# Order of the first feed-forward weight loads on the sync queue, and the scratch buffer of the residual squares

A Trainium2 kernel in raw Bass, reviewed for correctness before it was run.

## The reference

~~~python
import math
import jax, jax.numpy as jnp
from jax import lax
import numpy as np
D_MODEL = 2048
BATCH = 1
SEQ = 256
DEPTH = 1
N_MEM = 256
EPS = 1e-6
DA_HEADS = 8
DA_QK_DIM = 64
DA_V_DIM = 2 * DA_QK_DIM
DA_ROT_DIM = DA_QK_DIM // 4
ROPE_THETA = 500000.0
Q_BLOCK = 128
RET_HEADS = 8
RET_QK_DIM = 64
RET_V_DIM = 128
RET_ROT_BASE = 10000.0
RET_CHUNK = 128
MEM_HEADS = 4
MEM_HEAD_DIM = 256
D_FF = 256 * (-(-(8 * D_MODEL) // (3 * 256)))
DA_Q_W = DA_HEADS * 2 * DA_QK_DIM
DA_K_W = DA_HEADS * 2 * DA_QK_DIM
DA_V_W = DA_HEADS * DA_V_DIM
RET_Q_W = RET_HEADS * RET_QK_DIM
RET_K_W = RET_HEADS * RET_QK_DIM
RET_V_W = RET_HEADS * RET_V_DIM
RET_G_W = RET_HEADS * RET_V_DIM
MEM_W = MEM_HEADS * MEM_HEAD_DIM
N_BRANCH = 3
GATE_W = N_BRANCH * D_MODEL
IN_SIZES = (DA_Q_W, DA_K_W, DA_V_W, RET_Q_W, RET_K_W, RET_V_W, RET_G_W, MEM_W, GATE_W)
IN_COLS = DA_Q_W + DA_K_W + DA_V_W + RET_Q_W + RET_K_W + RET_V_W + RET_G_W + MEM_W + GATE_W
kernel_name = 'hybrid_diffattn_retention_memxattn_swiglu'
def _rms_norm(x, g):
    xf = x.astype(jnp.float32)
    out = xf * lax.rsqrt(jnp.mean(xf * xf, axis=-1, keepdims=True) + EPS)
    return (out * g.astype(jnp.float32)).astype(x.dtype)
def _rope(x, positions, rot_dim, theta):
    half = rot_dim // 2
    inv_freq = theta ** (-jnp.arange(half, dtype=jnp.float32) * 2.0 / rot_dim)
    ang = positions.astype(jnp.float32)[..., None] * inv_freq
    cos = jnp.cos(ang)[:, :, None, :]
    sin = jnp.sin(ang)[:, :, None, :]
    xf = x.astype(jnp.float32)
    x1 = xf[..., :half]
    x2 = xf[..., half:rot_dim]
    out = jnp.concatenate([x1 * cos - x2 * sin, x2 * cos + x1 * sin, xf[..., rot_dim:]], axis=-1)
    return out.astype(x.dtype)
def _split_cols(t, sizes):
    outs, start = [], 0
    for s in sizes:
        outs.append(t[..., start:start + s])
        start += s
    return outs
def _diff_attention(q, k, v, q_g, k_g, lq1, lk1, lq2, lk2, subln_g, positions, lambda_init):
    B, S, _ = q.shape
    H, d, dv = DA_HEADS, DA_QK_DIM, DA_V_DIM
    q = _rms_norm(q.reshape(B, S, H * 2, d), q_g)
    k = _rms_norm(k.reshape(B, S, H * 2, d), k_g)
    q = _rope(q, positions, DA_ROT_DIM, ROPE_THETA).astype(jnp.float32)
    k = _rope(k, positions, DA_ROT_DIM, ROPE_THETA).astype(jnp.float32)
    v = v.reshape(B, S, H, dv).astype(jnp.float32)
    lam = (jnp.exp(jnp.sum(lq1.astype(jnp.float32) * lk1.astype(jnp.float32)))
           - jnp.exp(jnp.sum(lq2.astype(jnp.float32) * lk2.astype(jnp.float32))) + lambda_init)
    scale = d ** -0.5
    nb = S // Q_BLOCK
    qb = q.reshape(B, nb, Q_BLOCK, H, 2, d).transpose(1, 0, 3, 4, 2, 5)
    kh = k.reshape(B, S, H, 2, d).transpose(0, 2, 3, 1, 4)
    vh = v.transpose(0, 2, 1, 3)
    key_pos = jnp.arange(S)
    def attend_block(args):
        q_blk, blk = args
        s = jnp.einsum('bhmqd,bhmkd->bhmqk', q_blk, kh) * scale
        q_pos = blk * Q_BLOCK + jnp.arange(Q_BLOCK)
        causal = key_pos[None, :] <= q_pos[:, None]
        s = jnp.where(causal, s, -jnp.inf)
        p = jax.nn.softmax(s, axis=-1)
        a = p[:, :, 0] - lam * p[:, :, 1]
        return jnp.einsum('bhqk,bhkv->bhqv', a, vh)
    o = lax.map(attend_block, (qb, jnp.arange(nb)))
    o = o.transpose(1, 0, 3, 2, 4).reshape(B, S, H, dv)
    o = _rms_norm(o, subln_g) * (1.0 - lambda_init)
    return o.reshape(B, S, H * dv)
def _retention(q, k, v, g, norm_g, positions):
    B, S, _ = q.shape
    H, dk, dv, C = RET_HEADS, RET_QK_DIM, RET_V_DIM, RET_CHUNK
    q = _rope(q.reshape(B, S, H, dk), positions, dk, RET_ROT_BASE).astype(jnp.float32)
    k = _rope(k.reshape(B, S, H, dk), positions, dk, RET_ROT_BASE).astype(jnp.float32) * (dk ** -0.5)
    v = v.reshape(B, S, H, dv).astype(jnp.float32)
    log_gamma = jnp.log(1.0 - 2.0 ** (-5.0 - jnp.arange(H, dtype=jnp.float32)))
    idx = jnp.arange(C, dtype=jnp.float32)
    rel = idx[:, None] - idx[None, :]
    inner_decay = jnp.where(rel >= 0, jnp.exp(log_gamma[:, None, None] * jnp.maximum(rel, 0.0)), 0.0)
    query_decay = jnp.exp(log_gamma[:, None] * (idx + 1.0))
    key_decay = jnp.exp(log_gamma[:, None] * (C - 1.0 - idx))
    chunk_decay = jnp.exp(log_gamma * C)
    nc = S // C
    def to_chunks(t):
        return t.reshape(B, nc, C, H, t.shape[-1]).transpose(1, 0, 3, 2, 4)
    def step(state, inp):
        qc, kc, vc = inp
        scores = jnp.einsum('bhnd,bhmd->bhnm', qc, kc) * inner_decay
        o_in = jnp.einsum('bhnm,bhmv->bhnv', scores, vc)
        o_cross = jnp.einsum('bhnd,bhdv->bhnv', qc, state) * query_decay[:, :, None]
        state = state * chunk_decay[:, None, None] + jnp.einsum('bhmd,bhmv->bhdv', kc * key_decay[:, :, None], vc)
        return state, o_in + o_cross
    state0 = jnp.zeros((B, H, dk, dv), jnp.float32)
    _, o = lax.scan(step, state0, (to_chunks(q), to_chunks(k), to_chunks(v)))
    o = o.transpose(1, 0, 3, 2, 4).reshape(B, S, H, dv)
    o = _rms_norm(o, norm_g).reshape(B, S, H * dv)
    return jax.nn.silu(g.astype(jnp.float32)) * o
def _memory_attention(q, mem, mem_norm_g, w_mem_kv, q_g, k_g):
    B, S, _ = q.shape
    M = mem.shape[1]
    H, d = MEM_HEADS, MEM_HEAD_DIM
    m = _rms_norm(mem, mem_norm_g)
    kv = m @ w_mem_kv
    k, v = kv[..., :MEM_W], kv[..., MEM_W:]
    q = _rms_norm(q.reshape(B, S, H, d), q_g).astype(jnp.float32)
    k = _rms_norm(k.reshape(B, M, H, d), k_g).astype(jnp.float32)
    v = v.reshape(B, M, H, d).astype(jnp.float32)
    s = jnp.einsum('bshd,bmhd->bhsm', q, k) * (d ** -0.5)
    p = jax.nn.softmax(s, axis=-1)
    o = jnp.einsum('bhsm,bmhd->bshd', p, v)
    return o.reshape(B, S, H * d)
def setup_inputs(seed: int = 0) -> dict:
    key = jax.random.key(seed)
    ks = jax.random.split(key, 32)
    f32 = jnp.float32
    def w(k, shape, fan_in):
        return jax.random.normal(k, shape, f32) * (fan_in ** -0.5)
    def gain(k, shape):
        return 1.0 + 0.02 * jax.random.normal(k, shape, f32)
    L, D = DEPTH, D_MODEL
    return {
        'x': jax.random.normal(ks[0], (BATCH, SEQ, D), f32),
        'mem': jax.random.normal(ks[1], (BATCH, N_MEM, D), f32),
        'positions': jnp.broadcast_to(jnp.arange(SEQ, dtype=jnp.int32)[None, :], (BATCH, SEQ)),
        'attn_norm_g': gain(ks[2], (L, D)),
        'w_in': w(ks[3], (L, D, IN_COLS), D),
        'da_q_norm_g': gain(ks[4], (L, DA_QK_DIM)),
        'da_k_norm_g': gain(ks[5], (L, DA_QK_DIM)),
        'da_lambda_q1': 0.1 * jax.random.normal(ks[6], (L, DA_QK_DIM), f32),
        'da_lambda_k1': 0.1 * jax.random.normal(ks[7], (L, DA_QK_DIM), f32),
        'da_lambda_q2': 0.1 * jax.random.normal(ks[8], (L, DA_QK_DIM), f32),
        'da_lambda_k2': 0.1 * jax.random.normal(ks[9], (L, DA_QK_DIM), f32),
        'da_subln_g': gain(ks[10], (L, DA_V_DIM)),
        'ret_norm_g': gain(ks[11], (L, RET_V_DIM)),
        'mem_norm_g': gain(ks[12], (L, D)),
        'w_mem_kv': w(ks[13], (L, D, 2 * MEM_W), D),
        'mem_q_norm_g': gain(ks[14], (L, MEM_HEAD_DIM)),
        'mem_k_norm_g': gain(ks[15], (L, MEM_HEAD_DIM)),
        'w_o_da': w(ks[16], (L, DA_V_W, D), DA_V_W),
        'w_o_ret': w(ks[17], (L, RET_V_W, D), RET_V_W),
        'w_o_mem': w(ks[18], (L, MEM_W, D), MEM_W),
        'w_out': w(ks[19], (L, D, D), D),
        'ffn_norm_g': gain(ks[20], (L, D)),
        'w_ffn_gate': w(ks[21], (L, D, D_FF), D),
        'w_ffn_up': w(ks[22], (L, D, D_FF), D),
        'w_ffn_down': w(ks[23], (L, D_FF, D), D_FF),
    }
def reference(x, mem, positions, attn_norm_g, w_in, da_q_norm_g, da_k_norm_g,
              da_lambda_q1, da_lambda_k1, da_lambda_q2, da_lambda_k2, da_subln_g,
              ret_norm_g, mem_norm_g, w_mem_kv, mem_q_norm_g, mem_k_norm_g,
              w_o_da, w_o_ret, w_o_mem, w_out, ffn_norm_g, w_ffn_gate, w_ffn_up, w_ffn_down):
    for l in range(DEPTH):
        lambda_init = 0.8 - 0.6 * math.exp(-0.3 * l)
        h = _rms_norm(x, attn_norm_g[l])
        proj = h @ w_in[l]
        da_q, da_k, da_v, r_q, r_k, r_v, r_g, m_q, gates = _split_cols(proj, IN_SIZES)
        o_da = _diff_attention(da_q, da_k, da_v, da_q_norm_g[l], da_k_norm_g[l],
                               da_lambda_q1[l], da_lambda_k1[l], da_lambda_q2[l], da_lambda_k2[l],
                               da_subln_g[l], positions, lambda_init).astype(x.dtype)
        o_ret = _retention(r_q, r_k, r_v, r_g, ret_norm_g[l], positions).astype(x.dtype)
        o_mem = _memory_attention(m_q, mem, mem_norm_g[l], w_mem_kv[l],
                                  mem_q_norm_g[l], mem_k_norm_g[l]).astype(x.dtype)
        g_da, g_ret, g_mem = _split_cols(gates, (D_MODEL, D_MODEL, D_MODEL))
        merged = (jax.nn.sigmoid(g_da) * (o_da @ w_o_da[l])
                  + jax.nn.sigmoid(g_ret) * (o_ret @ w_o_ret[l])
                  + jax.nn.sigmoid(g_mem) * (o_mem @ w_o_mem[l]))
        x = x + merged @ w_out[l]
        hf = _rms_norm(x, ffn_norm_g[l])
        x = x + (jax.nn.silu(hf @ w_ffn_gate[l]) * (hf @ w_ffn_up[l])) @ w_ffn_down[l]
    return x
_drawn_inputs = setup_inputs
def setup_inputs(seed=0):
    import zlib
    import numpy as np
    out = dict(_drawn_inputs(seed))
    spreads = {}
    factors = {'attn_norm_g': 2.802,
     'da_q_norm_g': 7.353,
     'da_k_norm_g': 6.263,
     'da_lambda_q1': 5.128,
     'da_lambda_k2': 8.0,
     'da_subln_g': 5.853,
     'ret_norm_g': 8.0,
     'mem_norm_g': 8.0,
     'mem_q_norm_g': 8.0,
     'mem_k_norm_g': 8.0,
     'ffn_norm_g': 4.287}
    for name, (base, spread) in spreads.items():
        noise = np.random.default_rng([zlib.crc32(name.encode()), seed]).standard_normal(out[name].shape)
        drawn = base * np.exp(spread * noise) if base else spread * noise
        out[name] = __import__('jax').numpy.asarray(drawn.astype(out[name].dtype))
    for name, factor in factors.items():
        out[name] = (out[name] * factor).astype(out[name].dtype)
    return out
~~~

## The kernel before

This version passed the check below.

Parts that the change does not touch are left out, as marked.

~~~python
from contextlib import ExitStack
import numpy as np
import concourse.bass as bass
from concourse import mybir
F32 = mybir.dt.float32
F32R = mybir.dt.float32r
I32 = mybir.dt.int32
ALU = mybir.AluOpType
ACT = mybir.ActivationFunctionType
AX = mybir.AxisListType
P = 128
D = 2048
TB = 2
TOK = TB * P
NCOL = 512
KD = D // P
EPS = 1e-6
LAMBDA_INIT = 0.2
DA_H, DA_D, DA_V, DA_ROT = 8, 64, 128, 16
RT_H, RT_D, RT_V = 8, 64, 128
MEM_H, MEM_D = 4, 256
DA_THETA, RT_THETA = 500000.0, 10000.0
D_FF = 5632
NF = D_FF // NCOL
# ... lines 25 to 27 left out
GATE_DA, GATE_RT, GATE_MEM = GATE0, GATE0 + D, GATE0 + 2 * D
RING = 4
G_KV, G_MQ, G_PROJ, G_MB, G_DB, G_RB, G_OUT, G_F0, G_F = 0, 32, 48, 144, 192, 240, 288, 320, 336
U_KV, U_MQ, U_PROJ, U_MB, U_DB, U_RB, U_OUT, U_F0 = 0, 2, 3, 9, 13, 17, 19, 21
KPAIR = (6, 0, 1, 2, 7, 3, 4, 5)
UNIT_PART = (0, 1, 3, 5, 7, 8, 10, 12, 14, 15, 16, 17)
PARTS, UNITS, SLOTS, RAWS, SUMS, NS = 18, 12, 5, 5, 3, 6
ALIGN = 8
SUM_PART = (2, 4, 6, 9, 11, 13)
N0, S0W, S0T, S1W, S1T, S2W, S2T, N1, S3W, S3T, S4W, S4T, S5W, S5T, D0, D1, D2, D3 = range(PARTS)
RB_KIND = ("nnnSnSSn", "nnSnSnSn")
RB_K = ((0, 1, 2, 5, 3, 6, 7, 4), (0, 1, 5, 2, 6, 3, 7, 4))
RB_FAST, RB_Q0, RB_Q1 = 3, 5, 8
MEM_PIECES = ((0, 2), (2, 4), (4, 8), (8, 12), (12, 16))
NEG = -1.0e30
FAR = 3.0e7
TWO_PI = (6.28125, 0.0019350051879882812, 3.019916050173085e-07)
ROUND = 12582912.0
# ... lines 46 to 50 left out
def program(nc, x, mem, positions, w_in, da_q_norm_g, da_k_norm_g, da_lambda_q1, da_lambda_k1,
# ... lines 52 to 55 left out
    NROT = DA_ROT // 2 + RT_D // 2
    R1 = DA_ROT // 2
    with ExitStack() as ctx:
        def sb(name, shape, dt=F32):
            return ctx.enter_context(nc.sbuf_tensor(name, shape, dt))
        def sem(name):
            return ctx.enter_context(nc.semaphore(name))
# ... lines 63 to 94 left out
        with ExitStack() as mixers:
            def mixer(name, shape, dt=F32):
                return mixers.enter_context(nc.sbuf_tensor(name, shape, dt))
# ... lines 98 to 101 left out
            oT_lo = mixer("oT_lo", [P, KD, TOK], F32R)
            kvm = mixer("kvm", [P, TB, D])
            branch = {}
            for stage in range(2):
                with ExitStack() as overlay:
                    for t in range(TB):
                        for name, shape, dt in (("r_cmb", [P, 4, 4, P], F32R), ("r_sum", [P, 4, NCOL], F32R if stage else F32),
                                                ("r_hi", [P, 4, NCOL], F32R), ("r_act", [P, 2 * NCOL], F32)):
                            branch[stage, name, t] = overlay.enter_context(nc.sbuf_tensor(f"{name}{t}_{stage}", shape, dt))
# ... lines 111 to 125 left out
        with ExitStack() as ffn:
            tile = {name: ffn.enter_context(nc.sbuf_tensor(name, shape, dt)) for name, shape, dt in layout}
# ... lines 128 to 134 left out
        sums_rest = [rest[f"sum{n}"] for n in range(SUMS)]
        sq_flat, qn_flat, pm_flat = (a[:].rearrange(r) for a, r in (
            (sq, "p t k d -> p (t k d)"), (qn, "p t k d -> p (t k d)"), (pm, "p b c -> p (b c)")))
        qkT = sq_flat.rearrange("p (j c) -> p j c", j=2)
        pT = qn_flat[:, 0:768].rearrange("p (j c) -> p j c", j=2)
        osb = pm_flat[:, 0:512].rearrange("p (a c) -> p a c", a=2)
        ret_prod = pm_flat[:, 0:512].rearrange("p (n c) -> p n c", n=4)
        diff_prod = pm_flat[:, 768:1280].rearrange("p (n c) -> p n c", n=4)
        v_head = pm_flat[:, 768:1280].rearrange("p (k d) -> p k d", k=2)
        dec = pm_flat[:, 768:1280].rearrange("p (j c) -> p j c", j=2)
        tanh_g = qn[:, :, :, P:2 * P]
        lam_in = pm_flat[:, 0:256].rearrange("p (a b d) -> p a b d", a=2, b=2)
        lam_pr = pm_flat[:, 256:384].rearrange("p (b d) -> p b d", b=2)
        ang = pm_flat[:, 384:544].rearrange("p (k t n) -> p k t n", k=2, t=TB)
        turns = pm_flat[:, 544:704].rearrange("p (k t n) -> p k t n", k=2, t=TB)
        memT = proj[:, :, 2 * D:3 * D].rearrange("p t (k c) -> p t k c", c=TOK)
        xT = proj[:, :, 0:D].rearrange("p t (k c) -> p t k c", c=TOK)
# ... lines 152 to 157 left out
        acc = [ctx.enter_context(nc.psum_tensor(f"acc{i}", [P, TB, NCOL], F32)) for i in range(2)]
        at = ctx.enter_context(nc.psum_tensor("at", [P, 4, 512], F32))
# ... lines 160 to 169 left out
        zeroed, masks = sem("zeroed"), sem("masks")
        row_sq, row_sum, row_mean, row_root = sem("row_sq"), sem("row_sum"), sem("row_mean"), sem("row_root")
        row_half = sem("row_half")
        col_ps, col_hi, col_lo = sem("col_ps"), sem("col_hi"), sem("col_lo")
        setup_v, setup_a = sem("setup_v"), sem("setup_a")
        end_done, end_added = sem("end_done"), sem("end_added")
# ... lines 176 to 178 left out
        M = phase_sems("mem", "squared summed mean root normed values turned copied scored maxed negmax exped recip "
                              "weighed pT_ps pT ov hi lo".split())
        A = phase_sems("da", "squared summed mean root scaled gained rprod rot turned copied scored masked maxed "
                             "negmax exped recip lrecip second mixed pT_ps pT ov osq osum omean oroot onorm oT_ps "
                             "hi lo".split())
        R = phase_sems("ret", "decays tanh rprod rot turned copied scored weighed ov osq osum omean oroot onorm gmul "
# ... lines 185 to 207 left out
        def fast_index(r, pos):
            return r * RB_FAST + RB_KIND[r][:pos].count("S") if RB_KIND[r][pos] == "S" else None
        def branch_pair(y):
            r, n = divmod(y, 24)
# ... lines 212 to 217 left out
        def unit(f, u):
            return (f - 1) * UNITS + u
        def unit_part(g):
            f, u = divmod(g, UNITS)
            return part(f + 1, UNIT_PART[u])
        def tiles(w, row0, col0):
            return w[ds(row0, 2 * P), ds(col0, NCOL)].rearrange("(k p) n -> p k n", p=P)
        w_in2, w_kv2, w_out2 = w_in[0], w_mem_kv[0], w_out[0]
        w_g2, w_u2, w_d2 = w_ffn_gate[0], w_ffn_up[0], w_ffn_down[0]
        @block.sync
        def _(sp):
            def load(w, row0, col0, g, s):
                if not (isinstance(g, int) and g < RING):
                    sp.wait_ge(lo_done, g - RING + 1)
                sp.dma_start(raw[:, s % RING], tiles(w, row0, col0)).then_inc(loaded[s % RING], 16)
            def load_chunk(w, row0, col0, g, s, n=KD // 2):
                for k in range(n):
                    load(w, row0 + 2 * P * k, col0, g + k, s + k)
            def const(dst, src, done):
                sp.dma_start(dst, src).then_inc(done, 16)
            def transposed(dst, src, k0, k1, done):
                sp.dma_start(dst[:, k0 // 8, k0 % 8:(k1 - 1) % 8 + 1, :],
                             src[k0 * P:k1 * P, :].rearrange("(k p) c -> p k c", p=P)).then_inc(done, 16)
            def mem_piece(n):
                transposed(memT, mem_t, *MEM_PIECES[n], memT_in[n])
            def rows(c0, src, t, done):
                sp.dma_start(proj[:, t, c0:c0 + D], src[0, t * P:(t + 1) * P, :]).then_inc(done[t], 16)
            load(w_kv2, 0, 0, 0, 0)
            const(g_cols[:], norm_gains, gains_in)
            mem_piece(0)
            for g in range(1, 32):
                if g in (1, 2, 4, 5):
                    mem_piece((1, 2, 4, 5).index(g) + 1)
                if g in (8, 11):
                    rows(0, mem, (g - 8) // 3, mem_in)
                if g in (15, 19):
                    rows(D, x, (g - 15) // 4, x_in)
                if g in (21, 23, 24, 26):
                    n = (21, 23, 24, 26).index(g)
                    sp.wait_ge(row_sq, 2)
                    transposed(xT, x_t, 4 * n, 4 * n + 4, xT_in[n])
                load(w_kv2, 2 * P * (g % 8), (g // 8) * NCOL, g, g)
            for dst, src in ((g_da[:, 0], da_q_norm_g), (g_da[:, 1], da_k_norm_g), (g_mem[:, 0], mem_q_norm_g),
                             (g_mem[:, 1], mem_k_norm_g), (g_sub[:], da_subln_g), (g_ret[:], ret_norm_g),
                             (lam_in[:, 0, 0], da_lambda_q1), (lam_in[:, 0, 1], da_lambda_q2),
                             (lam_in[:, 1, 0], da_lambda_k1), (lam_in[:, 1, 1], da_lambda_k2), (sc[:], shape_consts)):
                const(dst, src[0].partition_broadcast(P), const_in)
            with nc.allow_non_contiguous_dma(reason="256 positions, once"):
                const(pos_i[:], positions[0].rearrange("(t p) -> p t", p=P), const_in)
            with sp.Fori(0, 2) as n:
                load_chunk(w_in2, 0, n * NCOL + MQ0, n * 8 + G_MQ, 0)
            with sp.Fori(0, 12) as n:
                load_chunk(w_in2, 0, n * NCOL, n * 8 + G_PROJ, 0)
            for gate, wo, g0 in ((GATE_MEM, w_o_mem, G_MB), (GATE_DA, w_o_da, G_DB)):
                with sp.Fori(1, 5) as n:
                    load_chunk(w_in2, 0, n * NCOL + (gate - NCOL), n * 12 + (g0 - 12), 0)
                    load_chunk(wo[0], 0, n * NCOL - NCOL, n * 12 + (g0 - 4), 8, 4)
            for r in range(2):
                for n in range(16):
                    load(w_in2, 2 * P * RB_K[r][n // 2], GATE_RT + (2 * r + n % 2) * NCOL, G_RB + 24 * r + n, n)
                for c in range(2):
                    load_chunk(w_o_ret[0], 0, (2 * r + c) * NCOL, G_RB + 24 * r + 16 + 4 * c, 0, 4)
            sp.wait_ge(r_used, 2 * RB_FAST)
            for t in range(TB):
                sp.dma_start(proj[:, t, 0:D], x[0, t * P:(t + 1) * P, :]).then_inc(x_again, 16)
            with sp.Fori(0, 4) as n:
                load_chunk(w_out2, 0, n * NCOL, n * 8 + G_OUT, 0)
            load_chunk(w_g2, 0, 0, G_F0, 0)
            load_chunk(w_u2, 0, 0, G_F0 + 8, 8)
            sp.wait_ge(row_sq, 4 + 8)
            def quad(f, u):
                g = unit(f, u)
                r = g % RAWS
                if g >= RAWS:
                    sp.wait_ge(part_done, unit_part(g - RAWS) + 1)
                elif g >= 3:
                    sp.wait_ge(pair_used, G_F0 + (16 if g == 4 else 0))
                if u < 8:
                    q = KPAIR[u]
                    sp.dma_start(f_raw[r][:, 1:3], tiles(w_g2, 2 * P * q, f * NCOL)).then_inc(f_loaded[r], 16)
                    sp.dma_start(f_raw[r][:, 0:4:3], tiles(w_u2, 2 * P * q, f * NCOL)).then_inc(f_loaded[r], 16)
                else:
                    for k in range(0, 4, 2):
                        sp.dma_start(f_raw[r][:, k:k + 2], tiles(w_d2, (f - 1) * NCOL + k * P, (u - 8) * NCOL)
                                     ).then_inc(f_loaded[r], 16)
            for f in range(1, NF):
                for u in range(UNITS):
                    quad(f, u)
            for n in range(4):
                r = unit(NF, n) % RAWS
                sp.wait_ge(part_done, unit_part(unit(NF, n) - RAWS) + 1)
                for k in range(0, 4, 2):
                    sp.dma_start(f_raw[r][:, k:k + 2], tiles(w_d2, (NF - 1) * NCOL + k * P, n * NCOL)
                                 ).then_inc(f_loaded[r], 16)
            for n in range(3):
                sp.wait_ge(end_added, n + 1)
                sp.dma_start(out[0].rearrange("(t p) n -> p t n", p=P)[:, :, n * NCOL:(n + 1) * NCOL],
                             proj[:, :, n * NCOL:(n + 1) * NCOL]).then_inc(out_done, 16)
            for t in range(TB):
                sp.wait_ge(end_added, 4 + t)
                sp.dma_start(out[0, t * P:(t + 1) * P, D - NCOL:D], proj[:, t, D - NCOL:D]).then_inc(out_done, 16)
            sp.wait_ge(out_done, 16 * 5)
        @block.gpsimd
        def _(pool):
            nc.gpsimd.memset(ident[:], 0.0).then_inc(zeroed, 1)
            nc.gpsimd.memset(mask[:], 0.0).then_inc(zeroed, 1)
            nc.gpsimd.memset(minus_half[:], -0.5).then_inc(zeroed, 1)
            nc.gpsimd.iota(rel[:], pattern=[[1, 256]], base=0, channel_multiplier=-1,
                           allow_small_or_imprecise_dtypes=True).then_inc(zeroed, 1)
            pool.wait_ge(zeroed, 4)
            nc.gpsimd.affine_select(out=ident[:], in_=ident[:], compare_op=ALU.not_equal, fill=1.0, base=0,
                                    pattern=[[-1, P]], channel_multiplier=1).then_inc(masks, 1)
            nc.gpsimd.affine_select(out=mask[:], in_=mask[:], compare_op=ALU.is_ge, fill=NEG, base=0,
                                    pattern=[[-1, P]], channel_multiplier=1).then_inc(masks, 1)
            nc.gpsimd.affine_select(out=rel[:], in_=rel[:], compare_op=ALU.is_ge, fill=FAR, base=0,
                                    pattern=[[1, 256]], channel_multiplier=-1).then_inc(masks, 1)
            def row_roots(k):
                for t in range(TB):
                    pool.wait_ge(row_mean, 2 * k + t + 1 if k < 2 else 5)
                    nc.gpsimd.tensor_tensor(row_rstd[:, k, t:t + 1], row_ms[:, k, t:t + 1], minus_half[:, 0:1],
                                            ALU.pow).then_inc(row_root, 1)
            def head_roots(ready, done, i, n):
                pool.wait_ge(ready, i + 1)
                nc.gpsimd.tensor_tensor(rstd[:, 0:n], ms[:, 0:n], minus_half[:, 0:n], ALU.pow).then_inc(done, 1)
            row_roots(0)
            row_roots(1)
            with pool.Fori(0, MEM_H) as i:
                head_roots(M["mean"], M["root"], i, 4)
            with pool.Fori(0, 4) as i:
                head_roots(A["mean"], A["root"], i, 16)
                head_roots(A["omean"], A["oroot"], i, 4)
            with pool.Fori(0, 4) as i:
                head_roots(R["omean"], R["oroot"], i, 4)
            row_roots(2)
            for n in range(4 * (NF - 1)):
                pool.wait_ge(down_out, n + 1)
                pool.dma_start(proj[:, :, (n % 4) * NCOL:(n % 4 + 1) * NCOL], down[n % 2][:],
                               accum_op=ALU.add).then_inc(down_added[n % 2], 16)
        @block.scalar
        def _(act):
            def high(g, s):
                act.wait_ge(loaded[s % RING],
                            (g // RING + 2) * 16 if isinstance(g, int) else g * 4 + (32 - 4 * (s % RING)))
                act.wait_ge(pair_used, g + 1)
                act.activation(w_hi[:, s % RING], raw[:, s % RING], ACT.Copy).then_inc(hi_done, 1)
            def row_squares(k, t, ready, c0):
                act.wait_ge(ready, 16)
                if k == 0:
                    act.wait_ge(col_lo, KD)
                else:
                    act.wait_ge(row_sq, t + 1)
                act.activation(proj[:, t, 2 * D:3 * D], proj[:, t, c0:c0 + D], ACT.Square,
                               accum_out=row_ss[:, k, t:t + 1]).then_inc(row_sq, 1)
            def high_input(norm, ks, dst, src):
                for k in ks:
                    act.activation(dst[:, k, :], src[:, k // 8, k % 8, :], ACT.Copy,
                                   scale=g_cols[:, norm * KD + k:norm * KD + k + 1]).then_inc(col_hi, 1)
            def high_columns(n0, ks, dst, scale, shift=0):
                for k in ks:
                    act.wait_ge(col_ps, n0 + (k | 1 if n0 == 2 * KD else k) + 1 - 2 * KD)
                    act.activation(dst[:, (k + shift) % KD, :], column_home(k) if n0 == 2 * KD else at[:, k % 4, 0:TOK],
                                   ACT.Copy, scale=scale(k)).then_inc(col_hi, 1)
            def evacuate(g, p, norm, dst):
# ... lines 381 to 397 left out
            for s in range(32):
# ... lines 399 to 406 left out
                if s in (13, 15, 23, 31):
                    if s == 13:
                        act.wait_ge(row_root, 2)
                    n = (s - 6) // 8 if s == 13 else s // 8
                    evacuate(G_KV + 8 * n + 7, n % 2, 0, kvm[:, :, n * NCOL:(n + 1) * NCOL])
                if 22 <= s < 30:
                    if s % 2 == 0:
# ... lines 414 to 431 left out
            with act.Fori(0, MEM_H) as i:
                for s in range(16):
                    if s == 0:
                        act.activation(sq[:, :, 0, :], proj[:, :, ds(i * MEM_D + MQ0, MEM_D)], ACT.Square)
                        act.activation(sq[:, :, 1, :], kvm[:, :, ds(i * MEM_D, MEM_D)],
                                       ACT.Square).then_inc(M["squared"], 1)
                    if s == 2:
                        act.activation(v_head, kvm[:, :, ds(i * MEM_D + 1024, MEM_D)],
                                       ACT.Copy).then_inc(M["values"], 1)
                    if s == 4:
# ... lines 442 to 459 left out
            def diff_squares(i):
                act.activation(sq[:, :, 0, :], proj[:, :, ds(i * 256 + DA_Q0, 256)], ACT.Square)
                act.activation(sq[:, :, 1, :], proj[:, :, ds(i * 256 + DA_K0, 256)],
                               ACT.Square).then_inc(A["squared"], 1)
            for n in range(32):
                if n == 1:
# ... lines 466 to 475 left out
            def diff_attention(i, last):
                for s in range(12):
# ... lines 478 to 496 left out
                    if s == 9:
                        act.wait_ge(A["ov"], i + 1)
                        for j in range(2):
                            e = act.activation(sq[:, j, 0, :], at[:, 2 * j + 1, 0:256], ACT.Square)
                        e.then_inc(A["osq"], 1)
                    if s == 10 and not last:
# ... lines 503 to 512 left out
            with act.Fori(0, 4) as i:
                for s in range(12):
# ... lines 515 to 525 left out
                    if s == 7:
                        act.wait_ge(R["ov"], i + 1)
                        act.activation(sq[:, :, 0, :], at[:, 3, :].rearrange("p (a b) -> p a b", a=2),
                                       ACT.Square).then_inc(R["osq"], 1)
                    gate(i, s, G_DB, U_DB)
                    if s == 10:
                        act.wait_ge(R["oT_ps"], i + 1)
                        act.activation(oT_hi[:, ds(i * 2, 2), :], at[:, 0, :].rearrange("p (a b) -> p a b", a=2),
                                       ACT.Copy).then_inc(R["hi"], 1)
                    high(i * 12 + (G_DB + s), s)
            def high_second(g, s):
                act.wait_ge(loaded[s % RING], (g // RING + 2) * 16)
                act.wait_ge(pair_used, g + 1)
                act.activation(w_hi[:, s % RING, 1], raw[:, s % RING, 1], ACT.Copy).then_inc(hi_done, 1)
            def high_branch_sums(j):
                act.wait_ge(r_sum_done, j + 1)
                act.activation(r_hi[j % 2][:], r_sum[j % 2][:], ACT.Copy).then_inc(r_sum_hi, 1)
            def branch_gates(r):
                act.wait_ge(r_gate, 2 * r + 1)
                for t in range(TB):
                    e = act.activation(sg[:, t], sg[:, t], ACT.Tanh, scale=half_rstd[:, t:t + 1])
                e.then_inc(r_tanh, 1)
                act.wait_ge(r_gate, 2 * r + 2)
                for t in range(TB):
                    e = act.activation(gt[:, t], gt[:, t], ACT.Tanh, scale=half_rstd[:, t:t + 1])
                e.then_inc(r_tanh, 1)
            for x in range(48):
                r, s = divmod(x, 24)
                j, second = branch_pair(x + 4)
                if x == 2:
                    act.wait_ge(r_cmb, 5)
                    act.activation(r_cmb_hi[:, 0:RB_FAST], r_sum[1][:, 0:RB_FAST].rearrange(
                        "p q (c m) -> p q c m", c=4), ACT.Copy).then_inc(r_split, 1)
                if s == 14:
                    act.wait_ge(r_used, RB_FAST * (r + 1))
                    act.activation(sg[:, 0], at[:, 0, :], ACT.Copy).then_inc(r_p1, 1)
                if s == 17:
                    branch_gates(r)
                if r == 1 and s in (20, 21):
                    high_columns(2 * KD, range(4 * s - 80, 4 * s - 76), oT_hi, lambda k: 0.5, 8)
                if second:
                    high_second(G_RB + x, s)
                    high_branch_sums(j)
                else:
                    high(G_RB + x, s)
            high_columns(2 * KD, range(8, 12), oT_hi, lambda k: 0.5, 8)
            def residual_squares(n):
                act.wait_ge(acc_free[n % 2], U_OUT + n // 2 + 2)
                act.wait_ge(row_sq, 4 + 2 * n)
                for t in range(TB):
                    act.activation(kvm[:, t, 0:NCOL], proj[:, t, n * NCOL:(n + 1) * NCOL], ACT.Square,
                                   accum_out=x2_ss[:, t, n:n + 1]).then_inc(row_sq, 1)
            def residual_columns(n):
                high_columns(3 * KD, range(4 * n, 4 * n + 4), hT_hi, lambda k: g_cols[:, 2 * KD + k:2 * KD + k + 1])
            for s in range(32):
                if s == 2:
                    high_columns(2 * KD, range(12, KD), oT_hi, lambda k: 0.5, 8)
                if s >= 8 and s % 8 == 1:
                    residual_squares(s // 8 - 1)
                if s >= 8 and s % 8 == 2:
                    residual_columns(s // 8 - 1)
                high(G_OUT + s, s)
            residual_squares(3)
            def silu(g):
                act.wait_ge(pair_used, g + 1)
                for t in range(TB):
                    e = act.activation(sg[:, t], acc[0][:, t, :], ACT.Silu, scale=row_rstd[:, 2, t:t + 1])
                e.then_inc(acc_free[0], 1)
            def high_acts(f, dst, src):
                act.wait_ge(ff_ps, f)
                act.activation(dst[:, 0:4, :], src.rearrange("p b (a c) -> p (b a) c", a=2), ACT.Copy).then_inc(ff_hi, 1)
            for s in range(16):
                if s == 2:
                    residual_columns(3)
                if s == 8:
                    act.wait_ge(row_root, 6)
                    silu(G_F0 + 7)
                if s == 6:
                    act.wait_ge(cmb_f, 5)
                    act.activation(cmb_hi[:], sums[1][:].rearrange("p q (c m) -> p q c m", c=4),
                                   ACT.Copy).then_inc(cmb_split, 1)
                if s == 7:
                    act.wait_ge(cmb_f4, 5)
                    act.activation(cmb_hi4[:], sums[0][:, 2:4].rearrange("p q (c m) -> p q c m", c=4),
                                   ACT.Copy).then_inc(cmb_split, 1)
                if s < 12:
                    high(G_F0 + s, s)
            def slot_free(f, p):
                if part(f, p) < SLOTS:
                    act.wait_ge(pair_used, G_F0 + (16 if p >= 3 else 0))
                else:
                    act.wait_ge(part_done, part(f, p) + 1 - SLOTS)
            def quad_loaded(f, u):
                act.wait_ge(f_loaded[unit(f, u) % RAWS], 32 * (unit(f, u) // RAWS + 1))
            def high_whole(f, p, u):
                quad_loaded(f, u)
                slot_free(f, p)
                act.activation(f_hi[slot(f, p)][:], f_raw[unit(f, u) % RAWS][:], ACT.Copy).then_inc(part_hi, 1)
            def high_three(f, p, u):
                quad_loaded(f, u)
                slot_free(f, p)
# ... lines 627 to 681 left out
        def _(v):
# ... lines 683 to 689 left out
            def row_means(k):
                for t in range(TB):
                    v.wait_ge(row_sq, 2 * k + t + 1)
                    v.tensor_scalar(row_ms[:, k, t:t + 1], row_ss[:, k, t:t + 1], 1.0 / D, EPS, ALU.mult,
                                    ALU.add).then_inc(row_mean, 1)
            def low_columns(n0, ks, dst, hi, scale, shift=0):
                for k in ks:
                    v.wait_ge(col_hi, n0 + (k | 1 if n0 == 2 * KD else k) + 1)
                    v.scalar_tensor_tensor(out=dst[:, (k + shift) % KD, :],
                                           in0=column_home(k) if n0 == 2 * KD else at[:, k % 4, 0:TOK], scalar=scale(k),
                                           in1=hi[:, (k + shift) % KD, :].bitcast(F32), op0=ALU.mult,
                                           op1=ALU.subtract).then_inc(col_lo, 1)
            def low_input(norm, ks, dst, hi, src):
                for k in ks:
                    v.wait_ge(col_hi, norm * KD + k + 1)
                    v.scalar_tensor_tensor(out=dst[:, k, :], in0=src[:, k // 8, k % 8, :],
                                           scalar=g_cols[:, norm * KD + k:norm * KD + k + 1],
                                           in1=hi[:, k, :].bitcast(F32), op0=ALU.mult,
                                           op1=ALU.subtract).then_inc(col_lo, 1)
            def mean_squares(src, n, width, i, X, summed, mean):
                step(v.tensor_reduce(ss[:, 0:n], src, AX.X, ALU.add), X[summed], i + 1)
# ... lines 711 to 713 left out
            for s in range(RING):
                v.wait_ge(hi_done, s + 1)
                v.tensor_tensor(w_lo[:, s], raw[:, s], w_hi[:, s].bitcast(F32), ALU.subtract).then_inc(lo_done, 1)
                low_input(0, range(2 + 2 * s if s else 0, 4 + 2 * s), oT_lo, oT_hi, memT)
            for s in range(32):
                if s < 3:
# ... lines 720 to 760 left out
            with v.Fori(0, MEM_H) as i:
                for s in range(16):
                    if s == 0:
# ... lines 764 to 766 left out
                        for t in range(TB):
                            for k, src in enumerate((proj[:, t, ds(i * MEM_D + MQ0, MEM_D)],
                                                     kvm[:, t, ds(i * MEM_D, MEM_D)])):
                                e = v.scalar_tensor_tensor(out=qn[:, t, k, :], in0=src,
                                                           scalar=rstd[:, 2 * t + k:2 * t + k + 1],
# ... lines 772 to 827 left out
            def gated(i, s, g0, u0, first, n0):
                if s == 11:
                    v.wait_ge(pair_used, i * 12 + (g0 + 12))
                    v.wait_ge(acc_free[0], i + (u0 + 2))
                    dst = kvm[:, :, ds(i * NCOL, NCOL)]
                    e = v.scalar_tensor_tensor(out=dst if first else gt, in0=sg, scalar=1.0, in1=acc[1][:],
                                               op0=ALU.add, op1=ALU.mult)
                    e.then_inc(acc_free[1], 1)
# ... lines 836 to 893 left out
            with v.Fori(0, 4) as i:
                for s in range(12):
                    if s == 0:
                        H = RT_D // 2
# ... lines 898 to 997 left out
            def branch_merged(r, c):
                n, g = 2 * r + c, (sg, gt)[c]
                v.wait_ge(pair_used, G_RB + 24 * r + 20 + 4 * c)
                v.wait_ge(r_tanh, n + 1)
                dst = kvm[:, :, n * NCOL:(n + 1) * NCOL]
                step(v.scalar_tensor_tensor(out=g, in0=g, scalar=1.0, in1=at[:, 2 * c:2 * c + 2, :], op0=ALU.add,
                                            op1=ALU.mult), r_prod, n + 1)
                v.tensor_tensor(dst, dst, g, ALU.add).then_inc(merged, 1)
            branch_combinations()
            for x in range(48):
# ... lines 1008 to 1019 left out
                if second:
                    low_second(G_RB + x, s)
                    low_branch_sums(j)
                else:
                    low(G_RB + x, s)
                if x == 1:
# ... lines 1026 to 1054 left out
            for s in range(16):
                if s == 2:
                    residual_columns(3)
                if s == 3:
                    v.wait_ge(row_sq, 4 + 8)
                    step(v.tensor_reduce(row_ss[:, 2, :], x2_ss[:], AX.X, ALU.add), row_sum, 1)
                    v.tensor_scalar(row_ms[:, 2, :], row_ss[:, 2, :], 1.0 / D, EPS, ALU.mult,
                                    ALU.add).then_inc(row_mean, 1)
                if s == 4:
                    v.wait_ge(col_lo, 4 * KD)
                    combine(sums[0][:].rearrange("p b (k c) -> p (b k) c", c=TOK),
                            sums[0][:].rearrange("p q (k c) -> p q k c", k=2), mixed4, 0, 4, cmb_f)
# ... lines 1067 to 1074 left out
                if s < 12:
                    low(G_F0 + s, s)
            def low_whole(f, p, u):
                v.wait_ge(part_hi, part(f, p) + 1)
# ... lines 1079 to 1092 left out
            def sum_first(f, i, u):
# ... lines 1094 to 1099 left out
                elif i == 2:
                    v.wait_ge(pair_used, G_F0 + 16)
                v.wait_ge(f_loaded[unit(f, u) % RAWS], 32 * (unit(f, u) // RAWS + 1))
                v.tensor_tensor(t[:, 0:2], r[:, 1:4:2], r[:, 0:1].to_broadcast([P, 2, NCOL]),
# ... lines 1104 to 1125 left out
            def feed_forward(f):
# ... lines 1127 to 1131 left out
                if f == 1:
                    activations(G_F0 + 15, U_F0)
                    low_sums(f, S0T, 0)
                    low_acts(f, aT_lo, aT_hi, at[:, 0:2, :])
                    sum_rest(f, 1, 2)
                else:
                    low_sums(f, S0T, 0)
                    sum_rest(f, 1, 2)
# ... lines 1140 to 1187 left out
        def _(pe):
            def three_passes(s, hi, lo, k0, p, k, t, first, last):
                tok = slice(t * P, (t + 1) * P)
                dst = acc[p][:, t, :] if p < 2 else at[:, 2 * p - 4 + t, :]
                for n, (a, w) in enumerate(((hi, w_hi), (hi, w_lo), (lo, w_hi))):
                    e = pe.matmul(dst, a[:, k0 + k, tok], w[:, s % RING, k, :],
                                  start=first and k == 0 and n == 0, stop=last and k == 1 and n == 2)
                return e
            def pair(g, s, hi, lo, k0, p, first, last, col=None):
                pe.wait_ge(lo_done, g + 1)
                if col is not None:
                    pe.wait_ge(col_lo, col)
                for k in range(2):
                    for t in range(TB):
# ... lines 1202 to 1210 left out
            def turn_columns(n0, ks, src, c0):
                for k in ks:
                    pe.wait_ge(col_lo, n0 + k - 3)
                    for t in range(TB):
                        e = turn(at[:, k % 4, t * P:(t + 1) * P], src[:, t, c0 + k * P:c0 + (k + 1) * P])
# ... lines 1216 to 1219 left out
            for s in range(32):
                chunk_pair(G_KV + s, s, oT_hi, oT_lo, 0, s % 8, 8, U_KV + s // 16, (s // 8) % 2,
                           2 * s + 2 if s < 8 else None)
            pe.wait_ge(col_lo, 2 * KD)
            for s in range(16):
                chunk_pair(G_MQ + s, s, hT_hi, hT_lo, 0, s % 8, 8, U_MQ, s // 8)
# ... lines 1226 to 1262 left out
            def gate_branch(i, s, g0, u0, k0, outputs, count):
                if s == 8:
                    pe.wait_ge(outputs, count)
                if s < 8:
                    chunk_pair(i * 12 + (g0 + s), s, hT_hi, hT_lo, 0, s, 8, i + u0, 0)
                else:
                    chunk_pair(i * 12 + (g0 + s), s, oT_hi, oT_lo, k0, s - 8, 4, i + u0, 1)
            with pe.Fori(0, 4) as i:
# ... lines 1271 to 1351 left out
            def merged_columns(ks):
                for k in ks:
                    for t in range(TB):
                        e = turn(column_home(k)[:, t * P:(t + 1) * P], kvm[:, t, k * P:(k + 1) * P])
                    e.then_inc(col_ps, 1)
            def branch_plain(r, pos):
# ... lines 1358 to 1384 left out
            for r in range(2):
                for pos in range(8):
                    (branch_fast if RB_KIND[r][pos] == "S" else branch_plain)(r, pos)
                for n in range(8):
                    g = G_RB + 24 * r + 16 + n
# ... lines 1390 to 1401 left out
            for s in range(32):
                chunk_pair(G_OUT + s, s, oT_hi, oT_lo, 8 - 16 * (s % 8 > 3), s % 8, 8, U_OUT + s // 16, (s // 8) % 2,
                           2 * KD + max(4, 2 * s + 2) if s < 8 else None)
                if s == 1:
                    pe.wait_ge(merged, 8)
# ... lines 1407 to 1417 left out
            for s in range(16):
                chunk_pair(G_F0 + s, s, hT_hi, hT_lo, 0, s % 8, 8, U_F0, s // 8, 3 * KD + 2 * s + 2 if s < 8 else None)
                if s == 1:
                    pe.wait_ge(acc_free[1], U_F0 + 1)
# ... lines 1422 to 1430 left out
            def combined(i, c):
                return cmb_hi[:, i, c, :] if i < 4 else cmb_hi4[:, i - 4, c, :], cmb_lo[:, i, c, :]
            def plain(f, p, u, first, last):
                split_ready(f, p)
# ... lines 1435 to 1467 left out
            def feed_forward(f):
                if f == 1:
# ... lines 1470 to 1474 left out
                    plain_half(1).then_inc(part_done, 1)
                else:
                    pe.wait_ge(gated_up, f - 1)
                    pe.wait_ge(down_out, 4 * f - 5)
# ... lines 1479 to 1481 left out
                if f == 1:
                    pe.wait_ge(cmb_split, 4)
                else:
                    pe.wait_ge(down_out, 4 * f - 4)
                fast_weights(f, S0W, 1, 0)
# ... lines 1487 to 1515 left out
            for n in range(3):
                if n < 2:
                    pe.wait_ge(down_out, 4 * (NF - 1) - 1 + n)
                else:
                    pe.wait_ge(end_added, 1)
                down_chunk(NF, n, n, n, hT_hi, hT_lo)
# ... lines 1522 to 1525 left out
_INS = ['x', 'mem', 'positions', 'w_in', 'da_q_norm_g', 'da_k_norm_g', 'da_lambda_q1', 'da_lambda_k1',
        'da_lambda_q2', 'da_lambda_k2', 'da_subln_g', 'ret_norm_g', 'w_mem_kv', 'mem_q_norm_g',
        'mem_k_norm_g', 'w_o_da', 'w_o_ret', 'w_o_mem', 'w_out', 'w_ffn_gate', 'w_ffn_up', 'w_ffn_down']
def kernel(**inputs):
# ... lines 1530 to 1539 left out
    for name in _INS + list(laid_out):
        a = np.ascontiguousarray(laid_out[name] if name in laid_out else inputs[name])
        arrays[f"in_{name}"] = a
        args.append(nc.dram_tensor(f"in_{name}", a.shape, mybir.dt.from_np(a.dtype), kind="ExternalInput").ap())
    args.append(nc.dram_tensor("out_0", (1, TOK, D), F32, kind="ExternalOutput").ap())
# ... lines 1545 to 1548 left out
~~~

## The change

The sync queue held back every large feed-forward weight load until all residual squares were done, because those squares used `kvm` as scratch and the first raw feed-forward buffers lie over mixer memory. The change sends the throwaway squares to `pm_flat`, so `kvm` is dead once the merged columns have been split. The first three units of block 1 can then be fetched right after `col_lo` reaches `3 * KD`, ahead of the block-0 gate and up weights. This gives the DMA engines work earlier, while the output projection is still finishing.

~~~diff
--- before.py
+++ after.py
@@ -281,11 +281,8 @@
             for t in range(TB):
                 sp.dma_start(proj[:, t, 0:D], x[0, t * P:(t + 1) * P, :]).then_inc(x_again, 16)
             with sp.Fori(0, 4) as n:
                 load_chunk(w_out2, 0, n * NCOL, n * 8 + G_OUT, 0)
-            load_chunk(w_g2, 0, 0, G_F0, 0)
-            load_chunk(w_u2, 0, 0, G_F0 + 8, 8)
-            sp.wait_ge(row_sq, 4 + 8)
             def quad(f, u):
                 g = unit(f, u)
                 r = g % RAWS
                 if g >= RAWS:
@@ -299,10 +296,15 @@
                 else:
                     for k in range(0, 4, 2):
                         sp.dma_start(f_raw[r][:, k:k + 2], tiles(w_d2, (f - 1) * NCOL + k * P, (u - 8) * NCOL)
                                      ).then_inc(f_loaded[r], 16)
+            sp.wait_ge(col_lo, 3 * KD)
+            for u in range(3):
+                quad(1, u)
+            load_chunk(w_g2, 0, 0, G_F0, 0)
+            load_chunk(w_u2, 0, 0, G_F0 + 8, 8)
             for f in range(1, NF):
-                for u in range(UNITS):
+                for u in range(3 if f == 1 else 0, UNITS):
                     quad(f, u)
             for n in range(4):
                 r = unit(NF, n) % RAWS
                 sp.wait_ge(part_done, unit_part(unit(NF, n) - RAWS) + 1)
@@ -572,9 +574,9 @@
             def residual_squares(n):
                 act.wait_ge(acc_free[n % 2], U_OUT + n // 2 + 2)
                 act.wait_ge(row_sq, 4 + 2 * n)
                 for t in range(TB):
-                    act.activation(kvm[:, t, 0:NCOL], proj[:, t, n * NCOL:(n + 1) * NCOL], ACT.Square,
+                    act.activation(pm_flat[:, 0:NCOL], proj[:, t, n * NCOL:(n + 1) * NCOL], ACT.Square,
                                    accum_out=x2_ss[:, t, n:n + 1]).then_inc(row_sq, 1)
             def residual_columns(n):
                 high_columns(3 * KD, range(4 * n, 4 * n + 4), hT_hi, lambda k: g_cols[:, 2 * KD + k:2 * KD + k + 1])
             for s in range(32):
~~~

## The check

The check is the build for the chip, then a run in the instruction-level simulator with its race detector on. The run must end, and the outputs must be finite and agree with the reference within bounds. The ways it can end:

A. it passes
B. a data race: two accesses to the same memory (SBUF, PSUM or DRAM) that nothing orders, a PSUM bank conflict among them
C. a semaphore race: a wait that different increments can meet, or an increment or clear that is not ordered with a wait and can change what the wait sees
D. deadlock or hang: instructions wait on each other for ever, whether the build finds the cycle, the simulator stops, or the run times out
E. NaN or inf turns up in an output or on the way
F. wrong values: finite, but they differ from the reference by more than the check allows
G. a read of memory that was never written or still holds another tile's data, or an access out of bounds
H. the build refuses the kernel: no space, an operand or instruction that the hardware rules do not allow, or a check of the builder such as low-precision accumulation
I. the chip stops the program with an error

## The review, before the run

**`kvm` against the early loads.** The last useful readers of `kvm` are the PE turns in `merged_columns`. They raise `col_ps`, ACT then raises `col_hi`, and VectorE raises `col_lo`. `col_lo` gains KD = 16 for mem, 16 for x and 16 for the merged columns, so `sp.wait_ge(col_lo, 3 * KD)` waits for 48. That is after every turn. Columns 12..15 also follow `pe.wait_ge(merged, 8)`, hence the last `branch_merged`, which waits for `pair_used` = G_RB + 48. The `r_*` overlays are therefore finished too. This order looks sound.

**Units 0..2 against `oT`.** `quad` makes only g = 3 and 4 wait on `pair_used`, which suggests f_raw[0..2] avoid `oT_hi` and `oT_lo`. The layout lines are not shown, so some doubt remains. The same doubt covers whether `pm` lies under one of these three buffers.

**Later units.** Dropping `row_sq` 12 from the sync queue does not expose unit 3. The load of G_F0 + 15 waits for `lo_done` ≥ G_F0 + 12. VectorE reaches that only after its own `v.wait_ge(row_sq, 4 + 8)` at s == 3. Units 3 onward keep the old order transitively.

**Deadlock.** All 32 output-projection loads are issued before the new wait, and the last of them needs `lo_done` ≥ G_OUT + 28. The last merged columns are split early in that phase and need no later load. Units 0..2 have no other wait, so the queue moves on.

**Counts.** Units still go out as 0, 1, 2, 3, and so on. Each adds 32 to `f_loaded[r]`, and `range(3 if f == 1 else 0, UNITS)` neither skips nor repeats one. The `raw` ring order is unchanged. `row_sq` still gains two per n: 4, 6, 8, 10, 12.

**`pm_flat` against earlier users.** `ret_prod`, `osb` and `lam_in` share columns 0..511. Their work ends in the mixer phases, long before `act.wait_ge(acc_free[n % 2], U_OUT + n // 2 + 2)`. Shape and size are fine: 512 columns of at least 1280.

**The two squares of one n.** This place deserves the least trust. The old output was `kvm[:, t, 0:NCOL]`, with a separate region for each t. The new one is `pm_flat[:, 0:NCOL]` for both t. In `for t in range(TB)` two ACT activations now write the same 512 columns back to back. The only `row_sq` wait, `act.wait_ge(row_sq, 4 + 2 * n)`, stands before the loop.

For n = 0, t = 0 starts at `row_sq` 4 and raises it to 5 on completion. t = 1 needs 5 to be ordered after it, but nothing waits for 5. The same gap occurs at 7, 9 and 11.

The kernel itself shows that same-engine order is not trusted for such rewrites. In the old `residual_squares`, the `row_sq` wait protects only the reuse of the scratch from one n to the next, by the same engine. In `row_squares`, `act.wait_ge(row_sq, t + 1)` does the same when k = 1 rewrites the region of k = 0. The Trainium skill's "VectorE: DVE Perf Modes" measures that consecutive instructions without a semaphore need not see each other's completed writes, a ScalarE accumulator case among them. A detector that asks for a completion wait will report this write after write.

The values are discarded, and `accum_out=x2_ss[:, t, n:n + 1]` differs by t. The numbers would come out right, so this is an ordering fault and not a numerical one. Either `t * NCOL` in the slice or a wait for `4 + 2 * n + t` inside the loop would close it.

**Numerics, PSUM and build.** No arithmetic changes, no PSUM access moves, and no allocation is added.

Chances: A 0.19, B 0.73, C 0.01, D 0.02, E 0.01, F 0.02, G 0.01, H 0.01, I 0.00.

Forecast: B

## The result

The version failed with a data race.

~~~text
RaceCondition: Single-core race (core 0)
WRITE(pm) without proper synchronization with prior op WRITE(pm) which is Activation instruction #550, but this WRITE is only synchronized with Activation instructions through #547.
Prior Instruction I-2434 : ACT Activation wait:S[row_sq]>=4 out=[dt.float32@pm_set:[[1536, 128], [1, 512]], dt.float32@x2_ss_set:[[8, 128], [1, 1]]] in=[dt.float32@proj_set:[[14336, 128], [1, 512]], 0, 1, 0] func=ActivationFunctionType.Square  update:S[row_sq]++1
Current Instruction I-2435 : ACT Activation out=[dt.float32@pm_set:[[1536, 128], [1, 512]], dt.float32@x2_ss_set+4:[[8, 128], [1, 1]]] in=[dt.float32@proj_set+7168:[[14336, 128], [1, 512]], 0, 1, 0] func=ActivationFunctionType.Square  update:S[row_sq]++1
~~~

## The repair

A later version passed the same check. Against the failing version:

~~~diff
--- before.py
+++ after.py
@@ -569,19 +569,19 @@
                     high_second(G_RB + x, s)
                     high_branch_sums(j)
                 else:
                     high(G_RB + x, s)
             high_columns(2 * KD, range(8, 12), oT_hi, lambda k: 0.5, 8)
             def residual_squares(n):
                 act.wait_ge(acc_free[n % 2], U_OUT + n // 2 + 2)
                 act.wait_ge(row_sq, 4 + 2 * n)
                 for t in range(TB):
-                    act.activation(pm_flat[:, 0:NCOL], proj[:, t, n * NCOL:(n + 1) * NCOL], ACT.Square,
+                    act.activation(pm_flat[:, t * NCOL:(t + 1) * NCOL], proj[:, t, n * NCOL:(n + 1) * NCOL], ACT.Square,
                                    accum_out=x2_ss[:, t, n:n + 1]).then_inc(row_sq, 1)
             def residual_columns(n):
                 high_columns(3 * KD, range(4 * n, 4 * n + 4), hT_hi, lambda k: g_cols[:, 2 * KD + k:2 * KD + k + 1])
             for s in range(32):
                 if s == 2:
                     high_columns(2 * KD, range(12, KD), oT_hi, lambda k: 0.5, 8)
                 if s >= 8 and s % 8 == 1:
                     residual_squares(s // 8 - 1)
                 if s >= 8 and s % 8 == 2:
~~~

## Why

**The fault.** In `residual_squares`, the changed line writes `pm_flat[:, 0:NCOL]` for both values of `t`. The loop `for t in range(TB)` therefore issues two ScalarE activations that write the same 512 columns. No wait makes the second start after the first has finished. The only `row_sq` wait, `act.wait_ge(row_sq, 4 + 2 * n)`, stands before the loop.

The old line wrote `kvm[:, t, 0:NCOL]`. `kvm` is `[P, TB, D]`, so the two trips lay 2048 columns apart. The slice carried the `t`, and that kept the pair apart without any wait. Moving the scratch to `pm_flat` dropped the index.

**How the message comes about.** The first instruction waits for `row_sq>=4`, which is `4 + 2 * n` at n = 0. Its input starts at `proj_set` offset 0. The second reads from `+7168`, half of the 14336-element row, which is t = 1 with the same n. Its accumulator goes to `x2_ss_set+4`, again t = 1, n = 0. The two are the trips t = 0 and t = 1 of n = 0.

Both list the same output, `pm_set:[[1536, 128], [1, 512]]`, with no offset. The first raises `row_sq` from 4 to 5 when it completes. The second carries no wait, so nothing makes it wait for 5. The detector says so: the second write is ordered only after Activation instructions through #547, and the first is #550. The code has the same gap at n = 1, 2 and 3, where the missing values are 7, 9 and 11. The run stopped before showing those.

Between successive n there is no gap. Both squares of one n raise `row_sq` by two in all, and the next n waits for that total.

**The repair.** One line changes: the output becomes `pm_flat[:, t * NCOL:(t + 1) * NCOL]`. Trip t = 0 writes columns 0 to 511 and t = 1 writes 512 to 1023. The tool message shows a `pm` row of 1536 elements, so both fit. The two writes no longer share a byte, and no order between them is needed. This removes the overlap itself, so it is a cure and not a way of quieting the checker.

The wider slice also covers columns 512 to 1023, which `ang`, `turns`, `diff_prod`, `v_head` and `dec` use in part in other phases. The repaired version passes, so no conflict with those uses was found.

Keeping the shared columns and waiting for `4 + 2 * n + t` inside the loop should also order the pair. That is not run.

**What has nothing to do with it.** The sync-queue edits stay as they were in the repaired version:
- `sp.wait_ge(col_lo, 3 * KD)` before the early units;
- `quad(1, u)` for the first three units;
- the split range `range(3 if f == 1 else 0, UNITS)`;
- the removal of `sp.wait_ge(row_sq, 4 + 8)`.

The failing run alone says nothing about them, because it ended at this race. The passing run does: with only the slice changed, the early loads pass the detector and the values agree.

**Not settled.** The failing version's output values are not shown. That they would have been right is an argument from the code.

## On a chip

Probably no harm to the result: the code shown uses only `accum_out`, which goes to a separate `x2_ss` element for each `t`, and the squares left in `pm_flat` are thrown away. This rests on the code, part of which is left out; no chip run is shown, and the skill pages measure stale same-engine reads, not this pair of writes.

## The review in hindsight

The review named the fault and the letter. The deciding step was to compare the old and the new destination index by index: "The old output was `kvm[:, t, 0:NCOL]`, with a separate region for each t. The new one is `pm_flat[:, 0:NCOL]` for both t." It then placed the wait before the loop and counted `row_sq` 4 to 5 with no waiter for 5, which is the pair in the tool message. It also gave two cures, and one of them is the repair.

Its clearing of the early loads, the `f_loaded` order and the dropped `row_sq` wait is borne out by the repaired run, which keeps those edits.

One support is looser than it reads. The skill's measurement is of a later instruction reading stale data, a read after a write, while the fault is a write after a write. The stronger evidence was in the kernel: `row_squares` waits on `row_sq` before the same engine rewrites its scratch.

## What to carry to other kernels

When a scratch output moves to another buffer, compare the old and new slices for every loop index; an index that vanishes turns separate regions into one. Throwaway data still counts: here two ScalarE writes to the same bytes, with no wait between them, failed the race detector although the code shown uses only `accum_out`. A wait that stands before a loop orders the loop against what came earlier, not its trips against each other. Give each trip its own region, as the repair does, and check the added bytes against their other users.
